# A change to a kernel

A Trainium2 kernel in raw Bass. Each change is traced through the code before it is run; then its result is given, and at the end why.

## The inputs

From the reference program:

~~~python
D_MODEL = 1024
BATCH = 1
SEQ = 256
DEPTH = 1
D_MIX = D_MODEL
HG_WIDTH = D_MIX // 2
HG_DK = 128
HG_DV = 128
HG_HEADS = HG_WIDTH // HG_DV
HG_CHUNK = 64
NSA_WIDTH = D_MIX - HG_WIDTH
NSA_DH = 64
NSA_HEADS = NSA_WIDTH // NSA_DH
NSA_KV_HEADS = 2
NSA_GROUP = NSA_HEADS // NSA_KV_HEADS
CMP_LEN = 32
CMP_STRIDE = 16
SLC_LEN = 64
SLC_TOPK = 16
WIN = 512
Q_BLOCK = 128
PLE_DIM = 256
PEER_HEADS = 8
PEER_NKEYS = 128
PEER_N = PEER_NKEYS * PEER_NKEYS
PEER_DKEY = 256
PEER_TOPK = 16
PEER_TOKEN_BLOCK = 128
EPS = 1e-6
KV_WIDTH = NSA_KV_HEADS * NSA_DH
SPLIT_SIZES = (HG_WIDTH, HG_WIDTH, HG_WIDTH, HG_WIDTH, NSA_WIDTH,
               KV_WIDTH, KV_WIDTH, KV_WIDTH, KV_WIDTH, KV_WIDTH, KV_WIDTH, 3 * NSA_HEADS)
SPLIT_POINTS = tuple(int(v) for v in np.cumsum(SPLIT_SIZES)[:-1])
D_IN = int(sum(SPLIT_SIZES))
DEPTH_2 = 2
SB_HEADS = 8
SB_HEAD_DIM = 64
SB_WIDTH = SB_HEADS * SB_HEAD_DIM
RET_HEADS = 4
RET_HEAD_DIM = 128
RET_WIDTH = RET_HEADS * RET_HEAD_DIM
def setup_inputs(seed=0):
    out = dict(first_inputs(seed))
    for name, value in second_inputs(seed + 1).items():
        if name != "x":
            out[name + "_2"] = value
    return out
def setup_inputs(seed=0):
    import zlib
    import numpy as np
    out = dict(_drawn_inputs(seed))
    spreads = {}
    factors = {'hg_lb_logits': 4.315,
     'hg_out_norm': 3.004,
     'nsa_q_norm': 2.741,
     'nsa_k_norm': 2.976,
     'ple_gate_norm': 8.0,
     'sb_q_gain_2': 8.0,
     'sb_k_gain_2': 8.0,
     'ret_out_gain_2': 7.243,
     'gla_b_alpha_2': 3.708,
     'gla_out_gain_2': 7.808,
     'ffn_norm_g_2': 3.412,
     'ffn_conv_b_2': 8.0}
    for name, (base, spread) in spreads.items():
        noise = np.random.default_rng([zlib.crc32(name.encode()), seed]).standard_normal(out[name].shape)
        drawn = base * np.exp(spread * noise) if base else spread * noise
        out[name] = __import__('jax').numpy.asarray(drawn.astype(out[name].dtype))
    for name, factor in factors.items():
        out[name] = (out[name] * factor).astype(out[name].dtype)
    return out
~~~

## The kernel

This version passes the check below. Parts that the changes do not touch are left out, as marked.

~~~python
from contextlib import ExitStack
import numpy as np
import concourse.bass as bass
from concourse import mybir
F32 = mybir.dt.float32
U32 = mybir.dt.uint32
F32R = mybir.dt.float32r
I32 = mybir.dt.int32
ALU = mybir.AluOpType
ACT = mybir.ActivationFunctionType
X = mybir.AxisListType.X
P = 128
T, D = 256, 1024
TT, KD = T // P, D // P
EPS = 1e-6
# ... lines 16 to 21 stand in the diff
CMP_LEN, CMP_STRIDE = 32, 16
NCMP = (T - CMP_LEN) // CMP_STRIDE + 1
PH, NK, TOPK = 8, 128, 16
PAIRS = PH * TOPK
HPAIR = 2
UNITS = PH // HPAIR * TT
UROWS = HPAIR * TOPK
GATHER_SLOTS = 8
# ... lines 30 to 51 left out
C_COLS = {}
_at = 0
for _name, _n in (("ident", P), ("dist", TT * T), ("cbias", TT * NH * NCMP), ("cmask", TT * NCMP),
                  ("cos", TT * 64), ("sin", TT * 64), ("decay", HH * T), ("negstrict", P), ("negones", P),
# ... lines 56 to 61 left out
def shape_constants():
# ... lines 63 to 72 left out
    dc = (t[:, :, None] - cend).astype(np.float64)
# ... lines 74 to 116 left out
PLAN = bank_plan()
ROOTS = ["mix1", "nsa_qk", "hg", "kc", "nsa_o", "peer", "ple", "mix2a", "sbqk", "ret", "ffn2a", "mix2b", "gla", "ffn2b"]
# ... lines 119 to 123 left out
def two_blocks(nc, a, consts, out):
    with ExitStack() as ctx:
        def sb(name, shape, dt=F32):
            return ctx.enter_context(nc.sbuf_tensor(name, shape, dt))
        def sem(name):
            return ctx.enter_context(nc.semaphore(name))
        h = sb("h", [P, TT, D])
        hn = sb("hn", [P, TT, D])
        xT = sb("xT", [P, KD, T])
        with ExitStack() as outside_ffn:
            mixed, proj, arena, k2tok, state, wX = (outside_ffn.enter_context(nc.sbuf_tensor(*t, F32)) for t in (
# ... lines 135 to 158 left out
        std = sb("std", [P, len(ROOTS), 32])
# ... lines 160 to 175 left out
        ps = ctx.enter_context(nc.psum_tensor("ps", [P, 8, 512], F32))
        psf = ps[:].rearrange("p b n -> p (b n)")
        ident = cst[:, slice(*C_COLS["ident"])]
        def cview(name):
            return cst[:, slice(*C_COLS[name])]
        def block(i, n=1):
            return arena[:, i:i + n, :].rearrange("p a n -> p (a n)")
        def grid(ap, b, c):
            return ap.rearrange("p (b c) -> p b c", b=b, c=c)
        def tokens(lo, n, tt=None):
            v = proj[:].rearrange("p (t n) -> p t n", t=TT)
            return v[:, :, lo:lo + n] if tt is None else v[:, tt, lo:lo + n]
        def pair(turn):
            return psf[:, turn * 1024:(turn + 1) * 1024]
        gbc = block(7)
        vblock = state[0:NH * NCMP, 0, 512:1024].rearrange("p (h d) -> p h d", h=NH)
        pc = state[:, 1, 512:512 + TT * NH * NCMP].rearrange("p (t n) -> p t n", t=TT)
        pcT = state[0:NH * NCMP, 2, 512:512 + TT * P].rearrange("p (t n) -> p t n", t=TT)
        p_raw, pT = grid(proj[:, 6144:6656], TT, T), grid(proj[:, 6656:7168], 2, T)
        rows = mixed[:].rearrange("p a n -> p (a n)")
        g_rows, cw_rows, pe_rows = rows[:, 0:P], grid(rows[:, P:3 * P], 2, P), grid(rows[:, 3 * P:5 * P], 2, P)
        first_rows = rows[0:FIRST_ROWS, 5 * P:6 * P]
        w1 = wX[:].rearrange("p (k l m) -> p k l m", k=2, l=CMP_LEN)
        keys_raw, keysT = grid(wX[:, 0:2048], 16, P), grid(wX[:, 2048:4096], 16, P)
        ple = grid(wX[:, 0:2048], TT, D)
# ... lines 201 to 206 stand in the diff
        x_in = [sem(f"x_in{tt}") for tt in range(TT)]
        chunk_loaded = [sem(f"chunk_loaded{i}") for i in range(RING)]
        chunk_done = sem("chunk_done")
        pair_read = [sem("pair_read0"), sem("pair_read1")]
        cols_turned, cols_ready = sem("cols_turned"), sem("cols_ready")
        h_ready, ss_ready, var_ready, std_ready = map(sem, ("h_ready", "ss_ready", "var_ready", "std_ready"))
        src_ready, turn_done, xT_ready = map(sem, ("src_ready", "turn_done", "xT_ready"))
        dve_chain, act_chain, pool_chain = map(sem, ("dve_chain", "act_chain", "pool_chain"))
        lb_in, lb_exp = sem("lb_in"), sem("lb_exp")
        sig_ready = sem("sig_ready")
        cl_forget, cl_log, cl_diff, cl_exp, cl_ready = map(sem, ("cl_forget", "cl_log", "cl_diff", "cl_exp", "cl_ready"))
        cl_a_done, cl_a_ready, cl_k2_turned, cl_k2_ready = map(sem, (
            "cl_a_done", "cl_a_ready", "cl_k2_turned", "cl_k2_ready"))
        cl_add_done, cl_state_ready, cl_o_done, cl_o_read = map(sem, (
            "cl_add_done", "cl_state_ready", "cl_o_done", "cl_o_read"))
        qk_ready, qk_turned, qk_read = map(sem, ("qk_ready", "qk_turned", "qk_read"))
        blk_ready, hid_done, hid_ready, kvc_done, kvc_ready = map(sem, (
            "blk_ready", "hid_done", "hid_ready", "kvc_done", "kvc_ready"))
        kcd_ready, kc_turned, kcT_ready, vb_done, vb_ready = map(sem, (
            "kcd_ready", "kc_turned", "kcT_ready", "vb_done", "vb_ready"))
        cs_done, cs_shift, cs_exp, pc_ready, pc_turned, pcT_ready, oc_done = map(sem, (
            "cs_done", "cs_shift", "cs_exp", "pc_ready", "pc_turned", "pcT_ready", "oc_done"))
        s_done, s_shift, s_exp, p_turned, pT_ready, pv_done, o_read = map(sem, (
            "s_done", "s_shift", "s_exp", "p_turned", "pT_ready", "pv_done", "o_read"))
        keys_turned, keysT_ready, sk_done, sk_read, ple_turned, pleT_ready = map(sem, (
            "keys_turned", "keysT_ready", "sk_done", "sk_read", "ple_turned", "pleT_ready"))
        best_exp, idx_ready, dots_done, gelu_done, weights_ready = map(sem, (
            "best_exp", "idx_ready", "dots_done", "gelu_done", "weights_ready"))
        u_landed, v_landed = ([sem(f"{side}_landed{i}") for i in range(GATHER_SLOTS)] for side in "uv")
        u_used, v_pe_used, v_dve_used, diag_ready, slots_taken, units_taken = map(sem, (
            "u_used", "v_pe_used", "v_dve_used", "diag_ready", "slots_taken", "units_taken"))
        sb_z, sb_l, sb_sp, sb_suf, sb_t, sb_w, sb_wm, sb_o, ret_s, ret_d, ret_o = map(sem, (
# ... lines 239 to 244 stand in the diff
            src = a[name if name in a else name + "_2"]
            weights[name] = src[0].rearrange("(k p) n -> p k n", p=P)
        for layer in range(2):
            weights[f"up{layer}"] = a["ffn_w_up_2"][layer].rearrange("(k p) (u n) -> p k u n", p=P, u=2)
            weights[f"down{layer}"] = a["ffn_w_down_2"][layer].rearrange("(k p) n -> p k n", p=P)
        def unit_scores(u):
            return proj[:, 2048 + 512 * u:2048 + 512 * (u + 1)]
        def chunk_width(name, c):
            return min(512, weights[name].shape[2] - 512 * c)
        def slot(i):
            return ring[:, i % RING, :]
        def product_slot(i):
            name, c = CHUNKS[i]
            n = chunk_width(name, c)
            return slot(i)[:, 0:KD * n].rearrange("p (k n) -> p k n", k=KD)
# ... lines 260 to 266 left out
        def read_out(i, side=None):
            turn_, used = PLAN[i]
            if turn_ is None:
                turn_ = side
            return pair_read[turn_], used[turn_] + 1
        def after(name):
            return {"peer": read_out(CHUNK_AT["w_out"] + 1), "ple": (h_ready, 2),
                    "mix2a": (h_ready, 3), "ffn2a": read_out(CHUNK_AT["even_w_out"] + 1),
                    "mix2b": read_out(CHUNK_AT["down0"] + FCH - 1, 1),
                    "ffn2b": read_out(CHUNK_AT["odd_w_out"] + 1),
                    "end": read_out(CHUNK_AT["down1"] + FCH - 1, 1)}[name]
        blockctx = ctx.enter_context(nc.Block())
        @blockctx.sync
        def _(sp):
            for tt in range(TT):
                sp.dma_start(h[:, tt, :], a["x"][0, tt * P:(tt + 1) * P, :]).then_inc(x_in[tt], 16)
            for i, (name, c) in enumerate(CHUNKS):
                if i >= RING:
                    sp.wait_ge(chunk_done, i - RING + 1)
# ... lines 286 to 294 left out
                else:
                    n = chunk_width(name, c)
                    sp.dma_start(product_slot(i), weights[name][:, :, 512 * c:512 * c + n]).then_inc(chunk_loaded[i % RING], 16)
# ... lines 298 to 301 left out
        def _(pe):
            mm = nc.tensor.matmul
            def turn(name):
                n = TURNS.index(name)
                src = mixed if name.startswith("out") else hn
                pe.wait_ge(src_ready, n + 1)
# ... lines 308 to 314 left out
            def begin(i):
                turn_, used = PLAN[i]
                pe.wait_ge(chunk_loaded[i % RING], 16 * (i // RING + 1))
                for side in (0, 1):
                    if turn_ in (None, side) and used[side]:
                        pe.wait_ge(pair_read[side], used[side])
# ... lines 321 to 334 left out
            def chunked_linear(n, dv, q1, k1, q2, k2, value, add_banks, o_banks):
                pe.wait_ge(cl_ready, n + 1)
                for hd in range(HH):
                    for tt in range(TT):
                        for cc in range(2):
                            at = slice(tt * P + cc * CH, tt * P + cc * CH + CH)
# ... lines 341 to 371 left out
            def head_turns(n, src, count, bank0):
                for j in range(count):
                    for tt in range(TT):
                        last = nc.tensor.transpose(ps[:, bank0 + j // 2, (j % 2) * T + tt * P:(j % 2) * T + (tt + 1) * P],
                                                   src(j, tt), ident)
                    if j % 2:
                        last.then_inc(qk_turned, 1)
            pe.wait_ge(ident_in, 16)
            pe.wait_ge(first_in, 32)
            nc.tensor.transpose(ps[:, 0, 0:FIRST_ROWS], first_rows, ident[0:FIRST_ROWS, 0:FIRST_ROWS]).then_inc(cols_turned, 1)
# ... lines 382 to 384 left out
            for c in range(7):
# ... lines 386 to 397 left out
                last.then_inc(chunk_done, 1)
# ... lines 399 to 409 left out
            for side in (0, 1):
                pe.wait_ge(pair_read[side], PLAN[i0 + 7][1][side])
# ... lines 412 to 414 left out
            pe.wait_ge(qk_ready, 1)
# ... lines 416 to 435 left out
            mm(ps[0:NH * NCMP, 1, T:T + P], cview("sel")[0:NCMP, :], kvc[:, 2:4, :], start=True, stop=True).then_inc(vb_done, 1)
# ... lines 437 to 441 left out
            pe.wait_ge(qk_read, 4)
# ... lines 443 to 498 left out
            def plain_product(name, n):
                i1 = CHUNK_AT[name]
                for c in range(n):
                    begin(i1 + c)
                    by_tokens(i1 + c, 0, 512, 0).then_inc(chunk_done, 1)
# ... lines 504 to 513 left out
            for c in range(PH // HPAIR):
                begin(i1 + c)
                by_features(i1 + c, 2 * HPAIR).then_inc(chunk_done, 1)
                pe.wait_ge(*read_out(i1 + c))
                q_ = grid(proj[:, (c % 2) * 1024:(c % 2 + 1) * 1024], 2 * HPAIR, T)
                for tt in range(TT):
# ... lines 520 to 522 left out
                    for hc in range(2 * HPAIR):
                        last = mm(ps[:, 4 + u % 4, hc * P:(hc + 1) * P], q_[:, hc, tt * P:(tt + 1) * P], keysT[:, 2 * HPAIR * c + hc, :],
                                  start=True, stop=True)
                    last.then_inc(sk_done, 1)
            for side in (0, 1):
                pe.wait_ge(pair_read[side], PLAN[i1 + 4][1][side])
            pe.wait_ge(p_in, 16)
            i1 = CHUNK_AT["ple_proj"]
            begin(i1)
            for tt in range(TT):
                for k in range(2):
                    last = nc.tensor.transpose(ps[:, 0, k * T + tt * P:k * T + (tt + 1) * P], p_raw[:, tt, k * P:(k + 1) * P], ident)
# ... lines 535 to 537 left out
            for tt in range(TT):
                for half_ in range(2):
                    for k in range(2):
                        last = mm(ps[:, 2 * tt + half_, :], pT[:, k, tt * P:(tt + 1) * P], w[:, k, 512 * half_:512 * half_ + 512],
                                  start=(k == 0), stop=(k == 1))
            last.then_inc(chunk_done, 1)
            pe.wait_ge(sk_read, UNITS)
            for u in range(UNITS):
                for b in range(UROWS):
                    if V_ON_PE[b % GATHER_SLOTS]:
# ... lines 548 to 550 left out
                        for half_ in range(2):
                            last = mm(ps[:, 4 + 2 * (u % TT) + half_, :], diags[n % DIAGS], v_slots[b % GATHER_SLOTS][:, 512 * half_:512 * half_ + 512],
                                      start=(u < TT and b == 0), stop=(u >= UNITS - TT and pe_rows_before(u, b + 1) == (u + 1) * PE_PER_UNIT),
                                      skip_group_check=True)
                        last.then_inc(v_pe_used, 1)
            turn("ple")
# ... lines 557 to 610 stand in the diff
                    d_ = block(u % 2)[:, 0:T + P]
                    v_ = [tokens(2560 + u * DK, DK, tt) for tt in range(TT)]
                    mm(ps[:, 4, u * DK:(u + 1) * DK], d_[:, 0:P], v_[0], start=True, stop=True)
                    mm(ps[:, 5, u * DK:(u + 1) * DK], d_[:, P:T], v_[0], start=True, stop=False)
                    mm(ps[:, 5, u * DK:(u + 1) * DK], d_[:, T:T + P], v_[1], start=False, stop=True).then_inc(ret_o, 1)
            turn("out2")
# ... lines 617 to 621 left out
            def conv_ffn(layer):
                turn("ffn2" + "ab"[layer])
                i1 = CHUNK_AT[f"up{layer}"]
                for c in range(FCH):
                    begin(i1 + c)
                    for u in range(2):
                        j = FUNITS * layer + 2 * c + u
                        hi, lo = (w[:].rearrange("p (k n) -> p k n", k=KD) for w in unit_split(j))
                        for f in range(2):
                            o = psf[:, 1024 * PLAN[i1 + c][0] + 512 * u + T * f:][:, 0:T]
                            for step, (w, x_) in enumerate(((hi, x_hi), (lo, x_hi), (hi, x_lo))):
                                if c == u == f == 0 and step == 2:
                                    pe.wait_ge(x_lo_ready, layer + 1)
                                for k in range(KD):
                                    last = mm(o, w[:, k, f * P:(f + 1) * P], x_[:, k, :], start=(step == k == 0), stop=(step == 2 and k == KD - 1))
                        last.then_inc(unit_done if u == 0 else chunk_done, 1)
                i1 = CHUNK_AT[f"down{layer}"]
                for c in range(FCH):
                    begin(i1 + c)
# ... lines 641 to 648 left out
                    last.then_inc(chunk_done, 1)
# ... lines 650 to 652 left out
            for n in range(7):
# ... lines 654 to 660 left out
                last.then_inc(chunk_done, 1)
                if n == 1:
                    pe.wait_ge(small_in, 32)
                    pe.wait_ge(*read_out(i1))
# ... lines 665 to 667 left out
            for side in (0, 1):
                pe.wait_ge(pair_read[side], PLAN[i1 + 7][1][side])
# ... lines 670 to 678 left out
        def _(act):
# ... lines 680 to 691 left out
            def root(name, w, p=P):
                k = ROOTS.index(name)
                act.wait_ge(var_ready, k + 1)
                do(std[0:p, k, 0:w], var[0:p, k, 0:w], ACT.Sqrt).then_inc(std_ready, 1)
# ... lines 696 to 704 left out
            def chunk(i):
                act.wait_ge(chunk_done, i + 1)
                return pair(PLAN[i][0]).rearrange("p (t n) -> p t n", t=TT)
            def copy_tokens(i, col, n=512):
                src = chunk(i)
                do(tokens(col, n), src[:, :, 0:n], ACT.Copy).then_inc(pair_read[PLAN[i][0]], 1)
# ... lines 711 to 722 left out
            def keys_to_tokens(n):
                for tt in range(TT):
                    act.wait_ge(cl_k2_turned, 2 * n + tt + 1)
                    do(k2tok[:, tt, :], ps[:, 5 + tt, :], ACT.Copy).then_inc(cl_k2_ready, 1)
            lo, hi = C_COLS["ident"]
            act.dma_start(cst[:, lo:hi], consts[:, lo:hi]).then_inc(ident_in, 16)
            act.dma_start(first_rows[G_MIX:G_MIX + KD, :], a["mix_norm"][0].rearrange("(r c) -> r c", c=P)).then_inc(first_in, 16)
# ... lines 730 to 737 left out
            act.wait_ge(chunk_done, i0 + 1)
            do(block(0), pair(PLAN[i0][0]), ACT.Sigmoid).then_inc(sig_ready, 1)
            act.wait_ge(chunk_done, i0 + 2)
            do(block(1), pair(PLAN[i0 + 1][0]), ACT.Sigmoid).then_inc(sig_ready, 1)
# ... lines 742 to 747 left out
            do(tokens(HGT, 512), src, ACT.Sigmoid).then_inc(sig_ready, 1)
# ... lines 749 to 751 left out
            do(tokens(NKS, T), src[:, 1, :].rearrange("p (t n) -> p t n", t=TT), ACT.Copy).then_inc(pair_read[PLAN[i0 + 5][0]], 1)
            src = chunk(i0 + 6)
            do(gates[:], src[:, :, T:T + 24], ACT.Sigmoid)
            do(tokens(NKW, T), src[:, :, 0:T], ACT.Copy).then_inc(pair_read[PLAN[i0 + 6][0]], 1)
# ... lines 756 to 758 left out
            for b, g in enumerate((G_NQ, G_NQ, G_KS, G_KW)):
                act.wait_ge(qk_turned, b + 1)
                dst = block(2)[:, 512 * b:512 * b + 512] if b < 2 else block(6)[:, 512 * (b - 2):512 * (b - 1)]
                do(dst, ps[:, 4 + b, :], ACT.Copy, scale=gcol[:, g:g + 1]).then_inc(qk_read, 1)
# ... lines 763 to 777 left out
            for i in range(TT * NH + 2):
                if i >= 2:
# ... lines 780 to 782 left out
                    do(block(3)[:, (u % 2) * 512:][:, 0:512].rearrange("p (a n) -> p a n", a=2)[:, :, 0:nk],
                       ps[:, 6 + u % 2, :].rearrange("p (a n) -> p a n", a=2)[:, :, 0:nk], ACT.Copy).then_inc(pT_ready, 1)
# ... lines 785 to 789 left out
            do(wX[:, 2048:4096], psf[:, 2048:4096], ACT.Copy).then_inc(keysT_ready, 1)
# ... lines 791 to 794 left out
            for c in range(PH // HPAIR):
                act.wait_ge(chunk_done, i1 + c + 1)
                do(proj[:, (c % 2) * 1024:(c % 2 + 1) * 1024], pair(PLAN[i1 + c][0]), ACT.Copy).then_inc(pair_read[PLAN[i1 + c][0]], 1)
                for u in range(TT * c, TT * (c + 1)):
                    act.wait_ge(sk_done, u + 1)
                    do(unit_scores(u), ps[:, 4 + u % 4, :], ACT.Copy).then_inc(sk_read, 1)
            act.wait_ge(ple_turned, 1)
            do(pT.rearrange("p k t -> p (k t)"), ps[:, 0, :], ACT.Copy).then_inc(pleT_ready, 1)
            act.wait_ge(chunk_done, CHUNK_AT["ple_proj"] + 1)
            for side in (0, 1):
                do(ple[:, side, :], pair(side), ACT.Copy).then_inc(pair_read[side], 1)
            def logits_exp(u):
                part = slice(u * UROWS, (u + 1) * UROWS)
# ... lines 808 to 810 left out
            for u in range(UNITS):
                part = slice(u * UROWS, (u + 1) * UROWS)
# ... lines 813 to 817 left out
                for b in range(UROWS):
                    if V_ON_PE[b % GATHER_SLOTS]:
# ... lines 820 to 822 left out
                        do(diags[n % DIAGS], ident, ACT.Copy, scale=gatew[:, u * UROWS + b:u * UROWS + b + 1]).then_inc(diag_ready, 1)
            squares("ple")
            root("ple", TT)
            turn("ple")
            i1 = CHUNK_AT["ple_gate_w"]
            for c in range(2):
                act.wait_ge(chunk_done, i1 + c + 1)
                do(proj[:, c * 1024:(c + 1) * 1024], pair(PLAN[i1 + c][0]), ACT.Sigmoid).then_inc(pair_read[PLAN[i1 + c][0]], 1)
            squares("mix2a")
# ... lines 832 to 851 stand in the diff
                    e = block(4 + i % 2)[:, 0:W]
# ... lines 853 to 860 stand in the diff
                    do(e, e, ACT.Exp, scale=-1.0).then_inc(act_chain, 1)
                    chain += 1
                    act.wait_ge(act_chain, chain)
                    do(e, e, ACT.Ln, bias=1.0).then_inc(sb_l, 1)
                if i >= 1:
                    u = i - 1
                    act.wait_ge(sb_t, u + 1)
# ... lines 868 to 873 stand in the diff
                name = "ffn2" + "ab"[layer]
                squares(name)
                root(name, TT)
                turn(name)
                for c in range(FCH):
                    act.wait_ge(conv_ready, layer * FCH + c + 1)
                    e = conv[:, c % 2]
                    do(e, e, ACT.Silu).then_inc(conv_silu, 1)
# ... lines 882 to 886 left out
            act.wait_ge(chunk_done, i1 + 1)
            do(gaT[:], pair(PLAN[i1][0])[0:16, 0:T], ACT.Copy).then_inc(pair_read[PLAN[i1][0]], 1)
            act.wait_ge(chunk_done, i1 + 2)
            do(block(0), pair(PLAN[i1 + 1][0]), ACT.Copy, scale=DK ** -0.5).then_inc(pair_read[PLAN[i1 + 1][0]], 1)
# ... lines 891 to 899 left out
            act.wait_ge(chunk_done, i1 + 3)
            do(block(2), pair(PLAN[i1 + 2][0]), ACT.Copy).then_inc(pair_read[PLAN[i1 + 2][0]], 1)
            decays(1)
            last_decay(1)
            copy_tokens(i1 + 3, 1024)
            copy_tokens(i1 + 4, 1536)
            for c in (4, 5):
                src = chunk(i1 + c + 1)
                do(tokens(512 * c, 512), src, ACT.Sigmoid).then_inc(sig_ready, 1)
# ... lines 909 to 913 left out
        def _(dve):
            v = nc.vector
            links = [0]
            def link(ins):
                links[0] += 1
                ins.then_inc(dve_chain, 1)
                dve.wait_ge(dve_chain, links[0])
            def rsqrt(name, src, w, p=P, width=None):
                k = ROOTS.index(name)
                v.tensor_scalar(var[0:p, k, 0:w], src, 1.0 / width, EPS, ALU.mult, ALU.add).then_inc(var_ready, 1)
                dve.wait_ge(std_ready, k + 1)
                link(v.reciprocal(rstd[0:p, k, 0:w], std[0:p, k, 0:w]))
                return rstd[0:p, k, 0:w]
            def norm(name, gain=None):
# ... lines 928 to 930 left out
                for tt in range(TT):
                    ins = v.tensor_scalar(hn[:, tt, :], h[:, tt, :], r[:, tt:tt + 1], None, ALU.mult)
                    if tt and gain is None:
                        ins.then_inc(src_ready, 1)
                    elif tt:
                        link(ins)
                if gain is not None:
                    dve.wait_ge(gain_in, 16)
                    v.tensor_tensor(hn[:], hn[:], gain.unsqueeze(1).broadcast_to((P, TT, D)), ALU.mult).then_inc(src_ready, 1)
# ... lines 940 to 948 left out
            def residual(name, n=2):
                i1 = CHUNK_AT[name]
                for c in range(n):
                    dve.wait_ge(chunk_done, i1 + c + 1)
                    o = h[:, :, 512 * c:512 * (c + 1)]
                    v.tensor_tensor(o, o, pair(PLAN[i1 + c][0]).rearrange("p (t n) -> p t n", t=TT), ALU.add)\
                        .then_inc(pair_read[PLAN[i1 + c][0]], 1)
            def over(ap, shape):
                return ap.unsqueeze(len(shape) - 1).broadcast_to(shape)
            def chunk_decays(n):
# ... lines 959 to 964 left out
                else:
                    v.tensor_tensor_scan(block(4), reset[:], block(3), 0.0, ALU.mult, ALU.add).then_inc(cl_diff, 1)
# ... lines 967 to 995 left out
            def heads_rms(name, x, sq, n, w):
                link(v.tensor_tensor(sq, x, x, ALU.mult))
                k = ROOTS.index(name)
                link(v.tensor_reduce(std[:, k, 0:n], grid(sq, n, w), X, ALU.add))
                return rsqrt(name, std[:, k, 0:n], n, width=w)
# ... lines 1001 to 1018 left out
            dve.wait_ge(sig_ready, 1)
            v.scalar_tensor_tensor(block(0), pair(PLAN[i0][0]), DK ** -0.5, block(0), ALU.mult, ALU.mult).then_inc(pair_read[PLAN[i0][0]], 1)
            dve.wait_ge(sig_ready, 2)
            for hd in range(HH):
                f = grid(block(1), HH, T)[:, hd, :]
                ins = v.tensor_scalar(f, f, lbw[:, 5, hd:hd + 1], lbw[:, 0, hd:hd + 1], ALU.mult, ALU.add)
                if hd == 0:
                    ins.then_inc(pair_read[PLAN[i0 + 1][0]], 1)
# ... lines 1027 to 1030 left out
            dve.wait_ge(sig_ready, 3)
            gate = tokens(HGT, 512)
            src = pair(PLAN[i0 + 3][0]).rearrange("p (t n) -> p t n", t=TT)
            v.tensor_tensor(gate, src, gate, ALU.mult).then_inc(pair_read[PLAN[i0 + 3][0]], 1)
# ... lines 1035 to 1043 left out
            dve.wait_ge(*read_out(i0 + 6))
            dve.wait_ge(*read_out(i0 + 5))
            dve.wait_ge(*read_out(i0 + 4))
# ... lines 1047 to 1062 left out
            ins.then_inc(qk_ready, 1)
# ... lines 1064 to 1107 left out
            v.tensor_tensor(pc3, pc3, over(cst8[:, 0, :], (P, TT * NH, NCMP)), ALU.subtract).then_inc(cs_shift, 1)
# ... lines 1109 to 1116 left out
            v.tensor_tensor(pc3, pc3, over(cst8[:, 2, :], (P, TT * NH, NCMP)), ALU.mult).then_inc(pc_ready, 1)
            dve.wait_ge(pc_turned, 1)
            v.tensor_copy(pcT.rearrange("p t n -> p (t n)"), ps[0:NH * NCMP, 1, 0:T]).then_inc(pcT_ready, 1)
            def shift(u):
# ... lines 1121 to 1123 left out
                s_ = grid(block(0, 2)[:, (u % 4) * 512:(u % 4 + 1) * 512], 2, T)[:, :, 0:nk]
                d_ = grid(cview("dist"), TT, T)[:, tt, 0:nk].unsqueeze(1).broadcast_to((P, 2, nk))
                link(v.scalar_tensor_tensor(s_, d_, -SLOPES[hd], grid(ps[:, 4 + u % 2, :], 2, T)[:, :, 0:nk], ALU.mult, ALU.add))
                v.tensor_reduce(nmx[:, u, :], s_, X, ALU.max, negate=True).then_inc(s_shift, 1)
            def combine(tt):
# ... lines 1129 to 1137 left out
                shape = (P, NH, DH)
# ... lines 1139 to 1154 left out
            ins.then_inc(src_ready, 1)
# ... lines 1156 to 1216 left out
            def expert_weights(u):
                w_ = gatew[:, u * UROWS:(u + 1) * UROWS]
# ... lines 1219 to 1225 left out
                v.tensor_tensor(w_, w_, dots[:, u * UROWS:(u + 1) * UROWS], ALU.mult).then_inc(weights_ready, 1)
                dve.wait_ge(weights_ready, u + 1)
            def weighted_row(u, b):
# ... lines 1229 to 1233 left out
                v.scalar_tensor_tensor(o, v_slots[b % GATHER_SLOTS], gatew[:, u * UROWS + b:u * UROWS + b + 1], o,
                                       ALU.mult, ALU.add).then_inc(v_dve_used, 1)
# ... lines 1236 to 1255 left out
            for u in range(UNITS):
# ... lines 1257 to 1276 left out
                if u >= UNITS - TT:
# ... lines 1278 to 1281 left out
                    v.tensor_tensor(h[:, tt, :], h[:, tt, :], psf[:, 2048 + D * tt:2048 + D * (tt + 1)], ALU.add).then_inc(h_ready, 1)
# ... lines 1283 to 1286 left out
            for c in range(2):
                dve.wait_ge(*read_out(i1 + c))
                g_ = grid(proj[:, c * 1024:(c + 1) * 1024], TT, 512)
                link(v.tensor_tensor(g_, g_, ple[:, :, 512 * c:512 * (c + 1)], ALU.mult))
                ins = v.tensor_tensor(h[:, :, 512 * c:512 * (c + 1)], h[:, :, 512 * c:512 * (c + 1)], g_, ALU.add)
# ... lines 1292 to 1295 left out
            dve.wait_ge(*read_out(i1))
            dve.wait_ge(*read_out(i1 + 1))
            k = ROOTS.index("sbqk")
            for tt in range(TT):
                ins = v.tensor_tensor(block(4 + tt), tokens(0, 1024, tt), tokens(0, 1024, tt), ALU.mult)
            link(ins)
            link(v.tensor_reduce(std[:, k, 0:32], grid(block(4, 2), 32, DH), X, ALU.add))
            r = rsqrt("sbqk", std[:, k, 0:32], 32, width=DH)
            for tt in range(TT):
# ... lines 1305 to 1334 stand in the diff
                        dve.wait_ge(sb_w, i - 1)
                    z, l = ps[:, 4 + i % 2, 0:W], block(4 + i % 2)[:, 0:W]
                    lb, sp_ = block(4 + i % 2)[:, W:2 * W], block(6 + i % 2)[:, 0:W]
                    v.scalar_tensor_tensor(lb, z, 0.0, l, ALU.min, ALU.subtract)
                    link(v.scalar_tensor_tensor(sp_, z, 0.0, l, ALU.max, ALU.add))
                    v.tensor_tensor(diagonal(sp_), diagonal(sp_), strict, ALU.mult).then_inc(sb_sp, 1)
                if 1 <= i <= NH:
                    u = i - 1
# ... lines 1343 to 1369 stand in the diff
                i, w = unit_weights(j)
                dve.wait_ge(chunk_loaded[i % RING], 16 * (i // RING + 1))
                if j >= 2:
                    before, k = unit_weights(j - 2)[0], (j - 2) % FUNITS
                    if k < 2 * FCH and k % 2 == 0:
                        dve.wait_ge(unit_done, (j - 2) // FUNITS * FCH + k // 2 + 1)
                    else:
                        dve.wait_ge(chunk_done, before + 1)
                v.tensor_copy(w_hi[j % 2][:], w).then_inc(hi_ready, 1)
                dve.wait_ge(hi_ready, j + 1)
                part = slice(0, FHALF // 2)
                v.tensor_tensor(w_lo[j % 2][:, part], w[:, part], w_hi[j % 2][:, part].bitcast(F32), ALU.subtract).then_inc(lo_ready, 1)
            def conv_ffn(layer):
# ... lines 1383 to 1387 left out
                n, g = TURNS.index(name), TURN_GAIN[name]
                dve.wait_ge(xT_ready, 4 * (n + 1))
                for k in range(KD):
# ... lines 1391 to 1394 left out
                for c in range(FCH):
                    dve.wait_ge(unit_done, layer * FCH + c + 1)
                    split(j + 2 * c + 2)
                    u_, v_ = (grid(pair(PLAN[i1 + c][0])[:, 512 * m:512 * m + 512], 2, T) for m in range(2))
# ... lines 1399 to 1404 left out
                    for back in (1, 2):
                        for f in range(2):
                            ins = v.scalar_tensor_tensor(e[:, f, back:T], u_[:, f, 0:T - back], tap(2 - back, f), e[:, f, back:T], ALU.mult, ALU.add)
# ... lines 1408 to 1410 left out
                    dve.wait_ge(chunk_done, i1 + c + 1)
                    split(j + 2 * c + 3)
                    dve.wait_ge(conv_silu, layer * FCH + c + 1)
                    v.tensor_tensor(e, e, v_, ALU.mult).then_inc(pair_read[PLAN[i1 + c][0]], 1)
                    dve.wait_ge(*read_out(i1 + c))
                    two = slice(2 * c, 2 * c + 2)
# ... lines 1417 to 1420 left out
                dve.wait_ge(chunk_done, CHUNK_AT[f"down{layer}"] + FCH)
                for tt in range(TT):
                    v.tensor_tensor(h[:, tt, :], h[:, tt, :], pair(tt), ALU.add).then_inc(pair_read[tt], 1)
# ... lines 1424 to 1428 left out
            for hd in range(HH):
                ins = v.tensor_scalar(block(1)[:, hd * T:(hd + 1) * T], psf[:, 2048 + T * hd:2048 + T * (hd + 1)],
                                      gcol[:, G_BAL + hd:G_BAL + hd + 1], None, ALU.add)
            ins.then_inc(cl_forget, 1)
            dve.wait_ge(cl_forget, 2)
            v.tensor_scalar(block(6), block(1), 0.0, 1.0 / 16.0, ALU.min, ALU.mult).then_inc(alpha_read, 1)
            dve.wait_ge(alpha_read, 1)
            dve.wait_ge(cl_log, 2)
            link(v.scalar_tensor_tensor(block(3), block(5), -1.0 / 16.0, block(6), ALU.mult, ALU.add))
            chunk_decays(1)
            for c in (4, 5):
                dve.wait_ge(sig_ready, 5 + c - 4)
                g_ = tokens(512 * c, 512)
                src = pair(PLAN[i1 + c + 1][0]).rearrange("p (t n) -> p t n", t=TT)
                v.tensor_tensor(g_, src, g_, ALU.mult).then_inc(pair_read[PLAN[i1 + c + 1][0]], 1)
            chunk_states(1, GLA_DV, [[4, 7], [5, 6], [4, 7]])
            dve.wait_ge(cl_o_done, 4)
            link(v.tensor_copy(block(4, 2), psf[:, 0:2048]))
            r = heads_rms("gla", block(4, 2), block(6, 2), TT * HH, GLA_DV)
            o = grid(block(4, 2), TT * HH, GLA_DV)
            v.tensor_tensor(o, o, over(r, (P, TT * HH, GLA_DV)), ALU.mult).then_inc(cl_o_read, 1)
            dve.wait_ge(cl_o_read, 2)
            v.tensor_tensor(mixed[:], grid(block(4, 2), TT, 1024), tokens(2048, 1024), ALU.mult).then_inc(src_ready, 1)
# ... lines 1452 to 1455 left out
        def _(pool):
# ... lines 1457 to 1465 left out
            for col, n, src in ((G_OUT1, 4, a["hg_out_norm"][0]), (G_OUT1 + 4, 4, a["nsa_out_norm"][0]),
                                (G_PLE, KD, a["ple_gate_norm"][0]), (G_BAL, HH, a["gla_b_alpha_2"][0])):
                lines(col, n, src.rearrange("(r c) -> r c", c=P))
            for col, src in ((G_MIX2[0], a["mix_norm_g_2"]), (G_FFN2[0], a["ffn_norm_g_2"])):
                lines(col, 2 * KD, src.rearrange("l (r c) -> (l r) c", c=P))
# ... lines 1471 to 1483 left out
            for half_ in range(2):
                for kind in range(2):
                    pool.dma_start(w1[DH * half_:DH * half_ + DH, kind], a["cmp_w1"][0, kind].rearrange("(l d) m -> d l m", d=DH)).then_inc(w1_in, 16)
# ... lines 1487 to 1491 left out
            pool.wait_ge(src_ready, 2)
            pool.dma_start(p_raw, a["p"][0, 0].rearrange("(t p) d -> p t d", p=P)).then_inc(p_in, 16)
            def staged(side, u, half_, steps):
                pool.tensor_copy(stage[:, 2 * side + half_, :], routes[:, bass.ds(u * UROWS + half_ * TOPK, TOPK)]).then_inc(pool_chain, 1)
# ... lines 1496 to 1502 left out
            def gather_v(u, b):
                s_ = b % GATHER_SLOTS
# ... lines 1505 to 1509 left out
                pool.indirect_dma_start(v_slots[s_], None, a["peer_v"][0],
                                        bass.IndirectOffsetOnAxis(ap=stage[:, 2 + b // TOPK, b % TOPK:b % TOPK + 1], axis=0))\
                    .then_inc(v_landed[s_], 16)
# ... lines 1513 to 1554 left out
~~~

## The check

Each version is built for the chip and then run in the instruction-level simulator with its race detector on. The run must end, and the outputs must be finite and agree with the reference within bounds. A version can fail by a data race, a semaphore race, a deadlock, NaN or inf, wrong values, a read of memory that it has not written, or a refusal by the build. The simulator fills memory that was never written with NaN and refuses most reads of bytes that still belong to an earlier tile.

## Change 1, to the kernel above

~~~diff
--- before.py
+++ after.py
@@ -16,6 +16,7 @@
 BIG = 1e30
 CH = 64
 NCH = T // CH
+STICK_EVERY = 6
 HH, DK = 4, 128
 HG_DV, GLA_DV = 128, 256
 NH, NG, DH = 8, 2, 64
@@ -201,6 +202,8 @@
         xT_rows = xT[:].rearrange("p (t a) n -> p t (a n)", t=TT)
         v_slots = [mixed[:, 0, :], mixed[:, 1, :], xT_rows[:, 0, :], xT_rows[:, 1, :],
                    wX[:, 2048:3072], wX[:, 3072:4096], proj[:, 0:1024], proj[:, 1024:2048]]
+        rot, rot_sin = (wX[:, 0:2048].rearrange("p (t n) -> p t n", t=TT),
+                        state[:].rearrange("p c n -> p (c n)")[:, 0:2048].rearrange("p (t n) -> p t n", t=TT))
         diags = [state[:, 2, P * j:P * (j + 1)] for j in range(DIAGS)]
         gain_in, ident_in, consts_in, first_in, rows_blank, rows_in, w1_in, small_in, keys_in, p_in = map(sem, (
             "gain_in", "ident_in", "consts_in", "first_in", "rows_blank", "rows_in", "w1_in", "small_in", "keys_in", "p_in"))
@@ -239,6 +242,7 @@
             "sb_z", "sb_l", "sb_sp", "sb_suf", "sb_t", "sb_w", "sb_wm", "sb_o", "ret_s", "ret_d", "ret_o"))
         conv_ready, conv_silu, hidden_ready, x_lo_ready = map(sem, ("conv_ready", "conv_silu", "hidden_ready", "x_lo_ready"))
         hi_ready, lo_ready, lo2_ready, unit_done = map(sem, ("hi_ready", "lo_ready", "lo2_ready", "unit_done"))
+        sb_read, ret_sq = sem("sb_read"), sem("ret_sq")
         ple_sig, alpha_done, alpha_read, out_stored = map(sem, ("ple_sig", "alpha_done", "alpha_read", "out_stored"))
         weights = {}
         for name in ("w_in", "w_out", "peer_wq", "ple_gate_w", "even_w_in", "even_w_out", "odd_w_in", "odd_w_out"):
@@ -557,54 +561,85 @@
             plain_product("ple_gate_w", 2)
             turn("mix2a")
             i1 = CHUNK_AT["even_w_in"]
-            for c in range(7):
+            for c in range(3):
                 begin(i1 + c)
                 by_tokens(i1 + c, 0, 512, 0).then_inc(chunk_done, 1)
             pe.wait_ge(qk_ready, 2)
             head_turns(1, lambda j, tt: tokens(j * P, P, tt), 8, 4)
-            pe.wait_ge(qk_ready, 3)
-            for side in (0, 1):
-                pe.wait_ge(pair_read[side], PLAN[i1 + 7][1][side])
-            rot = block(4, 2).rearrange("p (t n) -> p t n", t=TT)
-            head_turns(2, lambda j, tt: rot[:, tt, j * P:(j + 1) * P], 8, 0)
             sqT, skT = grid(block(0), 4, T), grid(block(1), 4, T)
             rT = grid(block(2, 2), 8, T)
             def sticks(u):
                 at = slice(DH * (u % 2), DH * (u % 2) + DH)
                 mm(ps[:, 4 + u % 2, 0:T], skT[at, u // 2, 0:P], sqT[at, u // 2, :], start=True, stop=True)
                 mm(ps[:, 4 + u % 2, T:T + P], skT[at, u // 2, P:T], sqT[at, u // 2, P:T], start=True, stop=True).then_inc(sb_z, 1)
-            pe.wait_ge(qk_read, 8)
-            sticks(0)
-            sticks(1)
-            for i in range(NH + 2):
+            def suffixes(i):
+                pe.wait_ge(sb_sp, i + 1)
+                if i >= 2:
+                    pe.wait_ge(sb_t, i - 1)
+                sp_ = block(6 + i % 2)[:, 0:T + P]
+                o = ps[:, 6 + i % 2, :]
+                mm(o[:, 0:P], cview("negstrict"), sp_[:, 0:P], start=True, stop=True)
+                mm(o[:, P:T], cview("negstrict"), sp_[:, P:T], start=True, stop=False)
+                mm(o[:, P:T], cview("negones"), sp_[:, T:T + P], start=False, stop=True)
+                mm(o[:, T:T + P], cview("negstrict"), sp_[:, T:T + P], start=True, stop=True).then_inc(sb_suf, 1)
+            def stuck(u):
+                pe.wait_ge(sb_wm, u + 1)
+                if u >= 2:
+                    pe.wait_ge(sb_read, u - 1)
+                w_ = block(6 + u % 2)[:, T + P:2 * (T + P)]
+                v_ = [tokens(1024 + u * DH, DH, tt) for tt in range(TT)]
+                o = ps[:, 6 + u % 2, T + P:512]
+                mm(o[:, 0:DH], w_[:, 0:P], v_[0], start=True, stop=True)
+                mm(o[:, DH:2 * DH], w_[:, P:T], v_[0], start=True, stop=False)
+                mm(o[:, DH:2 * DH], w_[:, T:T + P], v_[1], start=False, stop=True).then_inc(sb_o, 1)
+            def head_step(i):
+                if i >= 2:
+                    stuck(i - 2)
                 if i < NH:
-                    pe.wait_ge(sb_sp, i + 1)
-                    if i >= 2:
-                        pe.wait_ge(sb_t, i - 1)
-                    sp_ = block(6 + i % 2)[:, 0:T + P]
-                    o = ps[:, 6 + i % 2, :]
-                    mm(o[:, 0:P], cview("negstrict"), sp_[:, 0:P], start=True, stop=True)
-                    mm(o[:, P:T], cview("negstrict"), sp_[:, P:T], start=True, stop=False)
-                    mm(o[:, P:T], cview("negones"), sp_[:, T:T + P], start=False, stop=True)
-                    mm(o[:, T:T + P], cview("negstrict"), sp_[:, T:T + P], start=True, stop=True).then_inc(sb_suf, 1)
+                    suffixes(i)
                 if i + 2 < NH:
                     sticks(i + 2)
-                if i >= 2:
-                    u = i - 2
-                    pe.wait_ge(sb_wm, u + 1)
-                    if u == 0:
-                        pe.wait_ge(qk_read, 12)
-                    w_ = block(6 + u % 2)[:, T + P:2 * (T + P)]
-                    v_ = [tokens(1024 + u * DH, DH, tt) for tt in range(TT)]
-                    mm(ps[:, 0, u * DH:(u + 1) * DH], w_[:, 0:P], v_[0], start=True, stop=True)
-                    mm(ps[:, 1, u * DH:(u + 1) * DH], w_[:, P:T], v_[0], start=True, stop=False)
-                    mm(ps[:, 1, u * DH:(u + 1) * DH], w_[:, T:T + P], v_[1], start=False, stop=True).then_inc(sb_o, 1)
+            free = 1 - PLAN[i1 + 6][0]
+            def rope_turns(kind):
+                pe.wait_ge(qk_ready, 3 + kind)
+                if kind == 0:
+                    pe.wait_ge(pair_read[free], PLAN[i1 + 7][1][free])
+                else:
+                    pe.wait_ge(qk_read, 9)
+                for j in range(HH):
+                    for tt in range(TT):
+                        last = nc.tensor.transpose(psf[:, 1024 * free + j * T + tt * P:][:, 0:P],
+                                                   rot[:, tt, (HH * kind + j) * P:(HH * kind + j + 1) * P], ident)
+                last.then_inc(qk_turned, 1)
+            n = 0
+            for c in range(3, 7):
+                begin(i1 + c)
+                w = product_slot(i1 + c)
+                for tt in range(TT):
+                    o = psf[:, 1024 * PLAN[i1 + c][0] + 512 * tt:][:, 0:512]
+                    for k in range(KD):
+                        last = mm(o, xT[:, k, tt * P:(tt + 1) * P], w[:, k, :], start=(k == 0), stop=(k == KD - 1))
+                        n += 1
+                        if k == KD - 1 and tt == TT - 1:
+                            last.then_inc(chunk_done, 1)
+                        if n == STICK_EVERY:
+                            pe.wait_ge(qk_read, 8)
+                            sticks(0)
+                            sticks(1)
+                        elif n % STICK_EVERY == 0 and n // STICK_EVERY - 2 < NH + 1:
+                            head_step(n // STICK_EVERY - 2)
+                        if c == 6 and n % 16 in (4, 14):
+                            rope_turns(n % 16 // 8)
+            head_step(NH + 1)
             for i in range(HH + 1):
                 if i < HH:
-                    if i >= 2:
+                    if i < 2:
+                        pe.wait_ge(qk_read, 10)
+                    else:
                         pe.wait_ge(ret_d, i - 1)
-                    mm(ps[:, 2 + i % 2, 0:T], rT[:, 4 + i, 0:P], rT[:, i, :], start=True, stop=True)
-                    mm(ps[:, 2 + i % 2, T:T + P], rT[:, 4 + i, P:T], rT[:, i, P:T], start=True, stop=True).then_inc(ret_s, 1)
+                    o = psf[:, 1024 * free + 512 * (i % 2):][:, 0:T + P]
+                    mm(o[:, 0:T], rT[:, 4 + i, 0:P], rT[:, i, :], start=True, stop=True)
+                    mm(o[:, T:T + P], rT[:, 4 + i, P:T], rT[:, i, P:T], start=True, stop=True).then_inc(ret_s, 1)
                 if i >= 1:
                     u = i - 1
                     pe.wait_ge(ret_d, u + 1)
@@ -832,20 +867,16 @@
             root("mix2a", TT)
             turn("mix2a")
             i1 = CHUNK_AT["even_w_in"]
-            for c in range(6):
+            for c in range(3):
                 copy_tokens(i1 + c, 512 * c)
-                if c == 2:
+                if c == 1:
                     root("sbqk", 32)
-            src = chunk(i1 + 6)
-            do(tokens(3072, 512), src, ACT.Sigmoid).then_inc(sig_ready, 1)
             for b, g in enumerate((G_SBQ, G_SBQ, G_SBK, G_SBK)):
                 act.wait_ge(qk_turned, 4 + b + 1)
                 do(block(b // 2)[:, 512 * (b % 2):512 * (b % 2) + 512], ps[:, 4 + b, :], ACT.Copy,
                    scale=gcol[:, g:g + 1]).then_inc(qk_read, 1)
-            for b in range(4):
-                act.wait_ge(qk_turned, 8 + b + 1)
-                do(block(2, 2)[:, 512 * b:512 * b + 512], ps[:, b, :], ACT.Copy).then_inc(qk_read, 1)
             W = T + P
+            free = 1 - PLAN[i1 + 6][0]
             chain = 0
             for i in range(NH + 1):
                 if i < NH:
@@ -853,8 +884,6 @@
                     act.wait_ge(sb_z, i + 1)
                     if i >= 2:
                         act.wait_ge(sb_sp, i - 1)
-                    if i < 2:
-                        act.wait_ge(qk_turned, 12)
                     do(e, ps[:, 4 + i % 2, 0:W], ACT.Abs).then_inc(act_chain, 1)
                     chain += 1
                     act.wait_ge(act_chain, chain)
@@ -868,6 +897,17 @@
                     if u >= 2:
                         act.wait_ge(sb_o, u - 1)
                     do(block(6 + u % 2)[:, W:2 * W], block(4 + u % 2)[:, W:2 * W], ACT.Exp).then_inc(sb_w, 1)
+                if i in (2, 5, 7):
+                    c = 3 + (2, 5, 7).index(i)
+                    copy_tokens(i1 + c, 512 * c)
+                if i == NH:
+                    for kind in range(2):
+                        act.wait_ge(qk_turned, 8 + kind + 1)
+                        do(block(2 + kind), pair(free), ACT.Copy).then_inc(qk_read, 1)
+            src = chunk(i1 + 6)
+            do(tokens(3072, 512), src, ACT.Silu).then_inc(pair_read[PLAN[i1 + 6][0]], 1)
+            act.wait_ge(ret_o, HH)
+            do(block(5), psf[:, 2048:3072], ACT.Square).then_inc(ret_sq, 1)
             root("ret", TT * HH)
             turn("out2")
             def conv_ffn(layer):
@@ -1305,30 +1345,27 @@
                 q = grid(tokens(0, 1024, tt), 2 * NH, DH)
                 ins = v.tensor_tensor(q, q, over(r[:, tt * 16:(tt + 1) * 16], (P, 2 * NH, DH)), ALU.mult)
             ins.then_inc(qk_ready, 1)
-            dve.wait_ge(*read_out(i1 + 3))
-            dve.wait_ge(*read_out(i1 + 4))
-            shape = (P, 2 * HH, 64)
-            for tt in range(TT):
-                x_ = tokens(1536, 1024, tt).rearrange("p (h e d) -> p h e d", h=2 * HH, e=2)
-                o = block(4 + tt).rearrange("p (h e d) -> p h e d", h=2 * HH, e=2)
+            def rope(tt, kind):
+                dve.wait_ge(*read_out(i1 + 3 + kind))
+                shape = (P, HH, 64)
+                at = slice(HH * kind * P, HH * (kind + 1) * P)
+                x_, o, t_ = (x.rearrange("p (h e d) -> p h e d", h=HH, e=2) for x in (
+                    tokens(1536 + 512 * kind, 512, tt), rot[:, tt, at], rot_sin[:, tt, at]))
                 cos, sin = (grid(cview(n_), TT, 64)[:, tt, :].unsqueeze(1).broadcast_to(shape) for n_ in ("cos", "sin"))
-                t_ = block(6 + tt).rearrange("p (h e d) -> p h e d", h=2 * HH, e=2)
                 v.tensor_tensor(t_[:, :, 0, :], x_[:, :, 1, :], sin, ALU.mult)
                 v.tensor_tensor(t_[:, :, 1, :], x_[:, :, 0, :], sin, ALU.mult)
                 v.tensor_tensor(o[:, :, 0, :], x_[:, :, 0, :], cos, ALU.mult)
                 link(v.tensor_tensor(o[:, :, 1, :], x_[:, :, 1, :], cos, ALU.mult))
                 v.tensor_tensor(o[:, :, 0, :], o[:, :, 0, :], t_[:, :, 0, :], ALU.subtract)
                 ins = v.tensor_tensor(o[:, :, 1, :], o[:, :, 1, :], t_[:, :, 1, :], ALU.add)
-            ins.then_inc(qk_ready, 1)
-            dve.wait_ge(sig_ready, 4)
-            gate = tokens(3072, 512)
-            src = pair(PLAN[i1 + 6][0]).rearrange("p (t n) -> p t n", t=TT)
-            v.tensor_tensor(gate, src, gate, ALU.mult).then_inc(pair_read[PLAN[i1 + 6][0]], 1)
+                if tt == TT - 1:
+                    ins.then_inc(qk_ready, 1)
+            free, gate = 1 - PLAN[i1 + 6][0], tokens(3072, 512)
             W = T + P
             def diagonal(ap):
                 return grid(ap, 3, P)[:, 0:3:2, :]
             strict = cview("sbmask").unsqueeze(1).broadcast_to((P, 2, P))
-            for i in range(NH + 2):
+            for i in range(NH + 3):
                 if i < NH:
                     dve.wait_ge(sb_l, i + 1)
                     if i >= 2:
@@ -1343,27 +1380,34 @@
                     dve.wait_ge(sb_suf, u + 1)
                     lb = block(4 + u % 2)[:, W:2 * W]
                     v.tensor_tensor(lb, lb, ps[:, 6 + u % 2, 0:W], ALU.add).then_inc(sb_t, 1)
-                if i >= 2:
+                if 2 <= i < NH + 2:
                     u = i - 2
                     dve.wait_ge(sb_w, u + 1)
                     w_ = diagonal(block(6 + u % 2)[:, W:2 * W])
                     v.tensor_tensor(w_, w_, strict, ALU.mult).then_inc(sb_wm, 1)
+                if i in (3, 4, 6, 7):
+                    rope(i % 2 if i > 4 else i - 3, i // 5)
+                if i >= 3:
+                    u = i - 3
+                    dve.wait_ge(sb_o, u + 1)
+                    v.tensor_copy(mixed[:, :, u * DH:(u + 1) * DH], grid(ps[:, 6 + u % 2, W:512], TT, DH)).then_inc(sb_read, 1)
             for i in range(HH):
                 dve.wait_ge(ret_s, i + 1)
                 if i >= 2:
                     dve.wait_ge(ret_o, i - 1)
-                if i < 2:
-                    dve.wait_ge(sb_o, NH)
                 dc = grid(cview("decay"), HH, T)[:, i, :]
-                v.tensor_tensor(block(i % 2)[:, 0:T], ps[:, 2 + i % 2, 0:T], dc, ALU.mult)
-                v.tensor_tensor(block(i % 2)[:, T:W], ps[:, 2 + i % 2, T:W], dc[:, 0:P], ALU.mult).then_inc(ret_d, 1)
-            v.tensor_copy(mixed[:, :, 0:512], grid(psf[:, 0:1024], TT, 512))
+                s_ = psf[:, 1024 * free + 512 * (i % 2):][:, 0:W]
+                v.tensor_tensor(block(i % 2)[:, 0:T], s_[:, 0:T], dc, ALU.mult)
+                v.tensor_tensor(block(i % 2)[:, T:W], s_[:, T:W], dc[:, 0:P], ALU.mult).then_inc(ret_d, 1)
+            dve.wait_ge(*read_out(i1 + 6))
             dve.wait_ge(ret_o, HH)
-            link(v.tensor_copy(block(4), psf[:, 2048:3072]))
-            r = heads_rms("ret", block(4), block(5), TT * HH, DK)
-            o = grid(block(4), TT * HH, DK)
-            link(v.tensor_tensor(o, o, over(r, (P, TT * HH, DK)), ALU.mult))
-            v.tensor_tensor(mixed[:, :, 512:1024], grid(block(4), TT, 512), gate, ALU.mult).then_inc(src_ready, 1)
+            link(v.tensor_tensor(grid(block(4), TT, 512), grid(psf[:, 2048:3072], TT, 512), gate, ALU.mult))
+            dve.wait_ge(ret_sq, 1)
+            k = ROOTS.index("ret")
+            link(v.tensor_reduce(std[:, k, 0:TT * HH], grid(block(5), TT * HH, DK), X, ALU.add))
+            r = rsqrt("ret", std[:, k, 0:TT * HH], TT * HH, width=DK)
+            v.tensor_tensor(mixed[:, :, 512:1024].rearrange("p t (h d) -> p t h d", h=HH), block(4).rearrange("p (t h d) -> p t h d", t=TT, h=HH),
+                            grid(r, TT, HH).unsqueeze(3).broadcast_to((P, TT, HH, DK)), ALU.mult).then_inc(src_ready, 1)
             turn("out2")
             residual("even_w_out")
             def split(j):
~~~

### Trace

1. Hunks in order.
- Constant `STICK_EVERY = 6`.
- New views `rot` (`wX[:, 0:2048]`) and `rot_sin` (first 2048 columns of `state`).
- New semaphores `sb_read`, `ret_sq`.
- PE: chunks 3 to 6 of `even_w_in` are interleaved with stick heads; stick outputs move from banks 0/1 to columns 384:512 of banks 6/7; rope transposes and retention scores use the `free` pair.
- ACT: three early copies, then copies of chunks 3, 4, 5 inside the head loop, rope copies at `i == NH`, a `Silu` for chunk 6 that increments `pair_read` in place of a `Sigmoid` that incremented `sig_ready`, and a `Square` of banks 4/5 into `block(5)`.
- DVE: rope in four parts, `sb_read` copies into `mixed`, gate multiply removed along with `dve.wait_ge(sig_ready, 4)`, retention norm reordered.

2. PE trip counts. `n` runs 1..64: chunk 3 is 1..16, chunk 4 17..32, chunk 5 33..48, chunk 6 49..64. n=6 issues sticks 0 and 1; n=12, 18, ..., 60 issue `head_step(0)` to `head_step(8)`; step 9 follows the loop. `n % 16 in (4, 14)` with c=6 gives n=52 (kind 0) and n=62 (kind 1). All eight heads are covered: `stuck(i - 2)` reaches u=7 at step 9.

3. Does the interleave deadlock? Assume alternating pairs; `bank_plan` is left out.
- `begin` for chunk 5 needs chunk 3 read, which is ACT i=2. That trip needs `sb_z` 3 (step 0) and `sb_t` 2 (DVE i=2, after `sb_suf` 2 from step 1). Both precede n=33.
- `begin` for chunk 6 needs ACT i=5: `sb_z` 6 (step 3), `sb_t` 5 (`sb_suf` 5, step 4), `sb_o` 3 (stuck(2), step 4). All precede n=49. Step 6 at n=48 needs `sb_wm` 5 from DVE i=6, which needs `sb_l` 7 after ACT copies chunk 4; that chunk finished at n=32.
- `rope_turns(0)` needs chunk 5 read at ACT i=7: `sb_t` 7 from step 6 and `sb_o` 5 from stuck(4), both by n=48.
- `rope_turns(1)` needs `qk_read` 9 at ACT i=8: `sb_t` 8 from step 7 (n=54), `sb_o` 6 from stuck(5) in the same step.
This region makes progress.

4. DVE rope indices: i=3 gives (0,0), i=4 (1,0), i=6 (0,1), i=7 (1,1). `qk_ready` becomes 3 at i=4 and 4 at i=7, matching `3 + kind`. The source columns 1536 and 2048 match `copy_tokens(i1 + c, 512 * c)` for c=3, 4. `qk_turned` reaches 8 in `head_turns(1, ...)`, then 9 and 10; ACT waits for 9 and 10.

5. Can `suffixes(i)` collide with the DVE copy of stick output i-2 in bank 6+i%2? The copy is in DVE trip i+1. Earlier in that trip `sb_t` work waits `sb_suf` for u=i, so `suffixes(i)` has completed. For the next use, `stuck(u)` waits `sb_read` u-1. For u=6, 7 no later suffix is issued. This closes.

6. Stick banks 4/5: `sticks(i + 2)` follows `suffixes(i)`, which waited `sb_sp` i+1, after DVE's last read of z. The `free` pair is overwritten by scores only after `qk_read` 10, so the ACT copies are done; later scores wait `ret_d`.

7. `rot` and `rot_sin` are fully written by the four rope parts before `qk_ready` 3 and 4 release each half to PE. `wX[:, 0:2048]` was last `ple`, read by DVE itself. `mixed[:, :, 0:512]` receives eight 64-column copies. All DVE operands are SBUF or one PSUM tensor, and the 4-D broadcast has three free dimensions.

8. ACT and DVE on banks 4/5. ACT: `act.wait_ge(ret_o, HH)` then `do(block(5), psf[:, 2048:3072], ACT.Square)`. DVE: `dve.wait_ge(ret_o, HH)` then a multiply reading `psf[:, 2048:3072]`. Nothing orders these two reads. The Trainium skill's PSUM page says two engines reading one bank and quadrant at once raise a collision, reads against reads included. DVE waits first for chunk 6's read, which ACT does before its own wait, so the overlap is real on the chip. Two reads are no memory race by bytes, so whether the check counts this pair is unsettled.

9. `sig_ready` total. In the version above the printed increments are three in the first block (`sig_ready` waits 1, 2, 3), one in the even layer (`do(tokens(3072, 512), src, ACT.Sigmoid).then_inc(sig_ready, 1)`, waited as 4), and two in the odd layer for c in (4, 5). DVE there waits `dve.wait_ge(sig_ready, 5 + c - 4)`, that is 5 and 6. The diff removes the even increment and its wait of 4; the replacement `Silu` increments `pair_read`. Does any hunk rewrite the odd-layer wait or add an increment? None: the last hunk ends at `def split(j)`, before the odd layer.

10. New count: 3 after the first block, still 3 after the even layer, then 4 and 5 in the odd layer. For c=4 DVE waits 5, reached only when the second sigmoid is done, provided PE can produce both chunks first. For c=5 it waits 6, which nothing printed supplies. Could a left-out increment fill it? The old waits of 4, 5 and 6 must each guard the matching sigmoid, so the old counts were exact there; an extra earlier increment would have let those waits pass early. DVE stops before `chunk_states(1, ...)`. PE and ACT then starve, PE on `pair_read`, and the output is never stored.

11. The other removed waits are accounted for: `qk_read` 12 is replaced by 10 in the retention loop, `sb_o` NH by the copies in trips 3..10, and the chunk 6 gate by `dve.wait_ge(*read_out(i1 + 6))`.

12. Ranking. The missing sixth `sig_ready` increment stops DVE on every schedule. The unordered reads of banks 4/5 come earlier in the run, but count only if the check reports a read-read bank conflict. The forecast is a hang in the last layer's gate multiply, with a bank conflict as the alternative.

Verdict before the run: it deadlocks (chance of passing: 3 in 100).

### Result

The version failed with a data race.

~~~text
PsumBankConflict: PSUM bank conflict (core 0): Activation READ(ps) and the earlier DVE READ(ps) both use PSUM bank 4, partitions 0-31, and nothing orders them: the earlier instruction is DVE instruction #919 and engine Activation is only synchronized with DVE instructions through #918.
Prior Instruction I-8486 : DVE TensorTensor wait:S[ret_o]>=4 out=[dt.float32@arena_set+4096:[[8192, 128], [1, 1024]]] in=[dt.float32@ps_set+2048:[[4096, 128], [1, 1024]], dt.float32@proj_set+3072:[[7168, 128], [3584, 2], [1, 512]]] op=AluOpType.mult  update:S[dve_chain]++1
Current Instruction I-6716 : ACT Activation wait:S[ret_o]>=4 out=[dt.float32@arena_set+5120:[[8192, 128], [1, 1024]]] in=[dt.float32@ps_set+2048:[[4096, 128], [1, 1024]], 0, 1, 0] func=ActivationFunctionType.Square  update:S[ret_sq]++1
~~~

## Trying a fix

Step 8 found this: ACT's `Square` and DVE instruction #919, both released by `ret_o` 4, read bank 4 unordered. DVE must wait for `ret_sq` before its multiply, not after. Steps 9 and 10 found the other slip: the odd layer's waits must become 4 and 5.

~~~diff
--- before.py
+++ after.py
@@ -1402,6 +1402,6 @@
             dve.wait_ge(*read_out(i1 + 6))
             dve.wait_ge(ret_o, HH)
+            dve.wait_ge(ret_sq, 1)
             link(v.tensor_tensor(grid(block(4), TT, 512), grid(psf[:, 2048:3072], TT, 512), gate, ALU.mult))
-            dve.wait_ge(ret_sq, 1)
             k = ROOTS.index("ret")
             link(v.tensor_reduce(std[:, k, 0:TT * HH], grid(block(5), TT * HH, DK), X, ALU.add))
@@ -1482,5 +1482,5 @@
             chunk_decays(1)
             for c in (4, 5):
-                dve.wait_ge(sig_ready, 5 + c - 4)
+                dve.wait_ge(sig_ready, c)
                 g_ = tokens(512 * c, 512)
                 src = pair(PLAN[i1 + c + 1][0]).rearrange("p (t n) -> p t n", t=TT)
~~~

`Square` needs only `ret_o` 4 and earlier ACT work, so the moved wait closes no cycle, and its completion orders both banks' reads. In the odd layer `c` gives 4 and 5, matching three earlier increments plus one per sigmoid. The remaining risk is a fault hidden behind these two: a left-out count of `qk_ready` or `qk_read`, or wrong values from the reordered retention norm. The printed lines show neither, so passing is likely. Chance of passing: 88 in 100.

The patched version passed the check.

The pass confirms that the two hunks together satisfy the check; the patched version was not run on a chip. The moved wait cures the fault, because ACT's read of banks 4 and 5 now completes before DVE's starts. It gives up the overlap of `Square` with the gate multiply, also where the two would be on different banks. The `sig_ready` hunk was not tested alone, so the run does not prove that it was needed.

## Why change 1 failed

The rule comes from the PSUM page of the Trainium skill: two engines must be ordered on one PSUM bank and quadrant, reads against reads included. Before the change DVE alone read the retention output in these columns, by `link(v.tensor_copy(block(4), psf[:, 2048:3072]))`, and squared its own SBUF copy.

The page reports that colliding reads mostly return wrong data and end with status 1004, so on a chip the run would report that error, mostly with wrong values, whenever they overlap (not run).

The trace in hindsight. Step 8 found the exact pair, then left it open: "whether the check counts this pair is unsettled". The check does count two unordered reads of one bank, and the step itself cited the rule. That two reads are no race by bytes does not bear on it, because this rule is about banks.

Step 12 then ranked a later stall above it. The unordered pair is in the even layer, before the odd layer's gate, and no semaphore orders it on any schedule, so it is met first.

Steps 9 and 10 hold up in the printed lines: three increments of `sig_ready` plus two make five, while `dve.wait_ge(sig_ready, 5 + c - 4)` asks for 6 at c=5. The failing run stopped before that place, and both hunks of the patched version went in together, so the forecast hang itself was never run.

Step 11 calls the other removed waits accounted for, but leaves out `act.wait_ge(qk_turned, 12)`. That wait guarded `block(4, 2)` against an overwrite by ACT while PE still turned `rot` out of it, as the removed copy loop's `act.wait_ge(qk_turned, 8 + b + 1)` at b=3 already did. It is no longer needed, because `rot` now lies in `wX`.

To carry over. When work on a PSUM result is split between ACT and DVE, check that something orders the two engines on each shared bank and quadrant, even if both only read; a common wait on the producing matmul does not.
